# A change to a kernel

A Trainium2 kernel in raw Bass. Each change is traced through the code before it is run; then its result is given, and at the end why.

## The inputs

From the reference program:

~~~python
D_MODEL = 1024
BATCH = 1
SEQ = 128
DEPTH = 2
DEC_BATCH = 1
DEC_SEQ = 512
PAST_LEN = 128
GRID_W = 64
N_EVEN = (DEPTH + 1) // 2
N_ODD = DEPTH // 2
ADA_CHUNKS = 6
EPS = 1e-6
HY_WIDTH = D_MODEL // 2
HY_ORDER = 2
HY_BANDS = 16
HY_EMB = 1 + 2 * HY_BANDS
HY_FFN = 64
S5_WIDTH = D_MODEL // 2
S5_CH = 16
S5_GROUPS = S5_WIDTH // S5_CH
S5_P = 64
ML_WIDTH = D_MODEL
ML_HEADS = 8
ML_DH = ML_WIDTH // ML_HEADS
ML_CHUNK = 128
PK_HEADS = 8
PK_DQ = 256
PK_HALF = PK_DQ // 2
N_KEYS = 128
N_EXPERTS = N_KEYS * N_KEYS
PK_TOPK = 16
PEER_BLOCK = 128
kernel_name = 'hyena_s5_mlstm_peer_diffusion_step'
~~~

The reference program's inputs, by name, type and shape:

~~~text
x_prompt: float32 [1, 128, 1024]
x_sample: float32 [1, 512, 1024]
state_s5_re: float32 [1, 1, 2, 32, 64]
state_s5_im: float32 [1, 1, 2, 32, 64]
state_mlstm_C: float32 [1, 1, 2, 8, 128, 128]
state_mlstm_n: float32 [1, 1, 2, 8, 128]
state_mlstm_m: float32 [1, 1, 2, 8]
c: float32 [1, 1024]
c_ctx: float32 [1024]
norm_g: float32 [2, 2, 1024]
ada_w: float32 [2, 1024, 6144]
ada_b: float32 [2, 6144]
final_g: float32 [1024]
ev_w_in: float32 [1, 1024, 2048]
hy_conv_w: float32 [1, 3, 1536]
hy_conv_b: float32 [1, 1536]
hy_w1: float32 [1, 33, 64]
hy_b1: float32 [1, 64]
hy_w2: float32 [1, 64, 64]
hy_b2: float32 [1, 64]
hy_w3: float32 [1, 64, 2048]
hy_freq: float32 [1, 64]
hy_decay: float32 [1, 2048]
hy_bias: float32 [1, 2, 512]
s5_a_re: float32 [1, 2, 32, 64]
s5_a_im: float32 [1, 2, 32, 64]
s5_b_re: float32 [1, 2, 32, 64, 16]
s5_b_im: float32 [1, 2, 32, 64, 16]
s5_c_re: float32 [1, 2, 32, 16, 64]
s5_c_im: float32 [1, 2, 32, 16, 64]
s5_log_step: float32 [1, 2, 32]
s5_d: float32 [1, 512]
s5_glu_w: float32 [1, 512, 512]
s5_glu_b: float32 [1, 512]
ev_w_out: float32 [1, 1024, 1024]
od_w_in: float32 [1, 1024, 4128]
od_gate_b: float32 [1, 4, 8]
ml_conv_w: float32 [1, 3, 2048]
ml_conv_b: float32 [1, 2048]
ml_norm_g: float32 [1, 1024]
od_w_out: float32 [1, 1024, 1024]
pk_w_q: float32 [2, 1024, 2048]
pk_keys: float32 [2, 8, 2, 128, 128]
pk_u: float32 [2, 16384, 1024]
pk_v: float32 [2, 16384, 1024]
~~~

## The kernel

This version passes the check below. Parts that the changes do not touch are left out, as marked.

~~~python
import math
from contextlib import ExitStack, contextmanager
import numpy as np
import concourse.bass as bass
from concourse import mybir
F32 = mybir.dt.float32
U32 = mybir.dt.uint32
I32 = mybir.dt.int32
ALU = mybir.AluOpType
ACT = mybir.ActivationFunctionType
AX = mybir.AxisListType
P = 128
# ... lines 13 to 16 left out
TOK = CTX + LAT
# ... lines 18 to 32 left out
    def then(self, ins, mark=None):
        self.count(ins)
        self.settle(mark)
# ... lines 36 to 46 left out
        before, was = self.n, self.at
# ... lines 48 to 79 left out
def norm_modulate(nc, ps, X, H, HT, ident, mod, gain, layer, shift, scale):
    with stage(nc, "rows_in", "squared", "rooted", "dve_line", "h_ready", "turned",
# ... lines 82 to 96 left out
        def _(act):
# ... lines 98 to 103 left out
            for n in range(2 * NT):
                act.wait_ge(turned, n + 1)
                t, q = n // 2, n % 2
                act.activation(HT[:, 4 * q:4 * q + 4, t * P:(t + 1) * P],
                               ps[:, (n % 4) * HALF:(n % 4 + 1) * HALF].rearrange("p (k c) -> p k c", k=4),
                               ACT.Copy).then_inc(copied, 1)
# ... lines 110 to 174 left out
def experts(nc, T, ps, X, mod, gates, ident, layer):
    names = [f"row_in{b}" for b in range(RING)]
    blocks = [f"block_in{b}" for b in range(BLOCKS)]
    with stage(nc, "rows_in", "squared", "ms_ready", "rooted", "h_ready", "turned", "ht_out",
# ... lines 179 to 182 left out
               "g_free", "g_in", *names, *blocks) as (
            ctx, (rows_in, squared, ms_ready, rooted, h_ready, turned, ht_out, keys_in, block_used,
# ... lines 185 to 187 left out
                  own_dots, own_gelu, g_free, g_in, *rings)):
# ... lines 189 to 247 left out
        def _(sp):
# ... lines 249 to 263 left out
            for c in range(P):
# ... lines 265 to 275 left out
                if c == 5 * KEYS_A_GROUP:
                    sp.wait_ge(g_free, 1)
                    for g in range(2):
                        sp.dma_start(g_row[:, g, :], mod_row(mod, layer, g, 5)).then_inc(g_in, 16)
# ... lines 280 to 312 left out
        def _(act):
            def turned_out(n):
# ... lines 315 to 318 left out
                act.activation(out[:, 4 * half_:4 * half_ + 4, t * P:(t + 1) * P],
                               ps[:, at_:at_ + HALF].rearrange("p (k c) -> p k c", k=4),
                               ACT.Copy).then_inc(ht_out, 1)
            def queries(c):
# ... lines 323 to 326 left out
                act.activation(qc[c % 2][:, 0:DENSE], ps[:, at_:at_ + DENSE], ACT.Copy)
                act.activation(qc[c % 2][:, DENSE:TOK], ps[:, at_ + HALF:at_ + HALF + NR * P],
                               ACT.Copy).then_inc(q_out, 1)
# ... lines 330 to 338 left out
            def columns(z):
                act.wait_ge(cols_turned, z + 1)
                at_ = (4 + z % 2) * HALF
                act.activation(cols[:, z].rearrange("p a t -> p (a t)"), ps[:, at_:at_ + 3 * P],
                               ACT.Copy).then_inc(cols_out, 1)
# ... lines 344 to 356 left out
            def spread_tile(z):
                for g in range(z * P // 4, (z + 1) * P // 4):
# ... lines 359 to 365 left out
                    act.activation(staged[k % 2][:, :, 4 * part:4 * part + 4, :],
                                   ps[:, at_:at_ + HALF].rearrange("p (t g j) -> p g t j", t=4,
                                                                   j=KEYS_A_GROUP),
                                   ACT.Copy).then_inc(spread_out, 1)
# ... lines 370 to 504 left out
        def _(dve):
# ... lines 506 to 645 left out
            def own_rows(x):
# ... lines 647 to 676 left out
                dve.wait_ge(g_in, 32)
# ... lines 678 to 701 left out
HYF = 64
EMB = 33
# ... lines 704 to 711 left out
def start(nc, T, ps, X, ident, cond_s, mod, KC, KS, spare):
    blocks = MOD_FIRST // HALF
    with stage(nc, "cond_in", "small_in", "decay_in", "ada_in0", "ada_in1", "x_in", "bias_in",
# ... lines 715 to 717 left out
               "dve_line", "act_line") as (
            ctx, (cond_in, small_in, decay_in, ada_in0, ada_in1, x_in, bias_in, dft_in, ident_set,
                  cond_ready, ada_used, rows_added, mod_out, x_ready, layer_done, args_ready,
                  sines_done, taps_raw, env_done, taps_done, ab_ready, sq_done, sums_done, rooted,
                  sqrt_done, dft_done, dft_out, dve_line, act_line)):
# ... lines 723 to 725 left out
        w1 = buf(ctx, nc, "hy_w1", [EMB, HYF])
# ... lines 727 to 749 left out
        def _(sp):
            for dst, src in ((z, "hy_z"), (w1, "hy_w1"), (w2, "hy_w2"), (col, "hy_cols"),
# ... lines 752 to 779 left out
        def _(pe):
# ... lines 781 to 793 left out
            sine_layer(w1, z)
# ... lines 795 to 831 left out
        def _(act):
            line = Line(act, act_line)
# ... lines 834 to 846 left out
            for n in range(4 * NT):
# ... lines 848 to 852 left out
                act.activation((KC, KS)[n // 2 % 2][:, n // 4, n % 2, :], ps[:, at:at + HALF],
                               ACT.Copy).then_inc(dft_out, 1)
# ... lines 855 to 914 left out
    line.then(dve.scalar_tensor_tensor(out=arg[:], in0=turn[:], scalar=-hi, in1=arg[:],
                                       op0=ALU.mult, op1=ALU.add))
    line.then(dve.scalar_tensor_tensor(out=arg[:], in0=turn[:], scalar=-(TWO_PI - hi),
                                       in1=arg[:], op0=ALU.mult, op1=ALU.add))
# ... lines 919 to 928 left out
def even_inputs(nc, T, ps, HT, VG, US, ident, mats, bias, mats_in):
    hyena, blocks = 3 * HYW // P, 16
    with stage(nc, "w_in0", "w_in1", "used", "x_out", "x_used", "taps_in", "conv_done", "turned",
# ... lines 932 to 987 left out
        def _(act):
            def drain(i, b, OUT, n):
                act.wait_ge(used, 2 * i + (b + 1))
                act.activation(OUT[:, n, CTX:TOK], ps[:, 2 * b * HALF:2 * b * HALF + LAT],
                               ACT.Copy)
                act.activation(OUT[:, n, 0:CTX], ps[:, (2 * b + 1) * HALF:(2 * b + 1) * HALF + CTX],
                               ACT.Copy).then_inc(x_out, 1)
            def place(i, b):
                act.wait_ge(turned, 2 * i + (b + 3))
                act.activation(VG[:, :, bass.ds(i * (2 * P) + b * P, P)],
                               ps[:, (4 + 2 * b) * HALF:(4 + 2 * b) * HALF + TOK]
                               .rearrange("p (t c) -> p t c", c=P), ACT.Copy).then_inc(vg_out, 1)
# ... lines 1000 to 1007 left out
            for b in range(2):
                drain(hyena // 2, b, US, b)
                place(hyena // 2 - 1, b)
            for b in range(2):
                drain(hyena // 2 + 1, b, US, 2 + b)
# ... lines 1013 to 1026 left out
def hyena_convolve(nc, ps, VG, KC, KS, MIXT, ident, mats, bias, mats_in):
    with stage(nc, "angles", "mixed", "lines", "z_ready", "turned", "out_done",
# ... lines 1029 to 1076 left out
        def _(act):
            for t in range(NT):
                act.wait_ge(turned, t + 1)
                at = (6 + t % 2) * HALF
                act.activation(MIXT[:, 0:4, t * P:(t + 1) * P], ps[:, at:at + HALF]
                               .rearrange("p (m c) -> p m c", c=P), ACT.Copy).then_inc(out_done, 1)
# ... lines 1083 to 1108 left out
PAIRS = 16
# ... lines 1110 to 1116 left out
    one(dve.scalar_tensor_tensor(out=y, in0=n, scalar=-0.693359375, in1=x, op0=ALU.mult, op1=ALU.add))
    one(dve.scalar_tensor_tensor(out=y, in0=n, scalar=0.693359375 - math.log(2.0), in1=y,
                                 op0=ALU.mult, op1=ALU.add))
# ... lines 1120 to 1128 left out
def s5(nc, T, ps, US, G, ident, out_re, out_im, cond_s, mod):
    with stage(nc, "par_in", "d_in", "dve_line", "act_line", "pool_line", "bd_ready", "bt_raw",
# ... lines 1131 to 1133 left out
            ctx, (par_in, d_in, dve_line, act_line, pool_line, bd_ready, bt_raw, bt_ready, bu_done,
# ... lines 1135 to 1144 left out
        par = buf(ctx, nc, "s5_par", [P, 5, 2 * PAIRS])
# ... lines 1146 to 1154 left out
        w1 = buf(ctx, nc, "s5_w1", [P, 2 * PAIRS])
# ... lines 1156 to 1158 left out
        fr = buf(ctx, nc, "s5_fr", [P, 2 * PAIRS])
        fi = buf(ctx, nc, "s5_fi", [P, 2 * PAIRS])
        whole = buf(ctx, nc, "s5_exponent", [P, 2 * PAIRS], I32)
        quarter = buf(ctx, nc, "quarter_turn", [P, 1])
        steps = buf(ctx, nc, "steps", [P, 2, TOK])
        dcol = buf(ctx, nc, "s5_d", [P, 4])
        Bd = buf(ctx, nc, "s5_Bd", [P, 2, 2, 4, 2 * S5C])
        Cd = buf(ctx, nc, "s5_Cd", [P, 3, 2, 4, 2 * S5C])
        BT = buf(ctx, nc, "s5_BT", [P, 2, 2, P])
        cur = buf(ctx, nc, "s5_cur", [P, 3, 2, 4])
        turns = buf(ctx, nc, "s5_turns_cur", [P, 3, 2, 4])
        k_t = buf(ctx, nc, "s5_whole", [P, TOK])
        lo_t = buf(ctx, nc, "s5_rest", [P, TOK])
        ang = buf(ctx, nc, "s5_angle", [P, 2, TOK])
        ang_abs = buf(ctx, nc, "s5_angle_abs", [P, TOK])
        trig = buf(ctx, nc, "s5_trig", [P, 2, 2, TOK])
        g_in = buf(ctx, nc, "s5_g_in", [P, 4, TOK])
        g = buf(ctx, nc, "s5_g", [P, 2, TOK])
        prod = buf(ctx, nc, "s5_prod", [P, 2, 4, TOK])
        st = buf(ctx, nc, "s5_states", [P, 2, 2, PAIRS])
        ucur = buf(ctx, nc, "s5_u", [P, TOK])
        dnow = buf(ctx, nc, "s5_d_cur", [P, 1])
        block = ctx.enter_context(nc.Block())
        BU = (slice(0, TOK), slice(1024, 1024 + TOK))
        Y0 = 4 * HALF
        BT0 = 6 * HALF
        ADA0 = 7 * HALF
        SCALE = 6.283185
        def block_units(a, m):
            return a.rearrange("p c (d k) -> p c d k", d=2)[:, :, :, bass.ds(m * 4, 4)]
        @block.sync
        def _(sp):
            for dst, src in ((par, "s5_par"), (B, "s5_B"), (C, "s5_C"), (dcol, "s5_d")):
                sp.dma_start(dst[:], T[src]).then_inc(par_in, 16)
            sp.dma_start(steps[:], T["s5_steps"].partition_broadcast(P)).then_inc(d_in, 16)
            def ada_load(n, b):
                sp.dma_start(ada[:, b, :], T["ada_rest"][n]).then_inc(ada_in[b], 16)
                sp.dma_start(ada_b[:, b, :], T["ada_b"][:, bass.ds(n * MOD_W + MOD_FIRST, MOD_W)]
                             ).then_inc(ada_in[b], 16)
            def ada_store(n, b):
                sp.wait_ge(ada_copied, n + 2)
                sp.dma_start(mod[:, bass.ds(n * MOD_W + MOD_FIRST, MOD_W)], rows[:, b, :]
                             ).then_inc(mod_out[b], 16)
            for b in range(2):
                ada_load(b, b)
            with sp.Fori(0, MOD_BLOCKS // 2 - 1) as i:
                for b in range(2):
                    sp.wait_ge(ada_used, i * 2 + (b + 1))
                    ada_load(i * 2 + (b + 2), b)
                    ada_store(i * 2 + b, b)
            for b in range(2):
                ada_store(MOD_BLOCKS - 2 + b, b)
                sp.wait_ge(mod_out[b], 16 * MOD_BLOCKS // 2 + 16)
            sp.wait_ge(y_done, 8)
            for part, out in ((0, out_re), (1, out_im)):
                sp.dma_start(out.rearrange("d (k g) s -> (g s) d k", g=2), st[:, part],
                             allow_slow_non_contiguous=True).then_inc(states_out, 16)
            sp.wait_ge(states_out, 32)
        @block.gpsimd
        def _(pool):
            line = Line(pool, pool_line)
            pool.wait_ge(d_in, 16)
            pool.wait_ge(bd_ready, 1)
            with line.loop(0, 4, 1 + UNITS * 7) as m:
                line.then(pool.tensor_copy(turns[:], block_units(hl, m)), mark)
                for u in range(UNITS):
                    q, d = u // 2, u % 2
                    b = u % 2
                    both, hi, lo = (turns[:, c, d, q:q + 1] for c in range(3))
                    s, a = steps[:, d, :], ang[:, b, :]
                    line.then(pool.tensor_scalar(k_t[:], s, both, ROUND, ALU.mult, ALU.add), mark)
                    wait_apart(pool, turn_used, m * UNITS + (u + 1), mark)
                    line.then(pool.tensor_scalar(k_t[:], k_t[:], 1.0, -ROUND, ALU.mult, ALU.add), mark)
                    line.then(pool.tensor_scalar(a, s, hi, 0.0, ALU.mult, ALU.add), mark)
                    line.then(pool.tensor_scalar(lo_t[:], s, lo, 0.0, ALU.mult, ALU.add))
                    line.then(pool.tensor_tensor(a, a, k_t[:], ALU.subtract))
                    line.then(pool.tensor_tensor(a, a, lo_t[:], ALU.add), mark)
                    line.then(pool.tensor_scalar(a, a, 0.5, -0.5, ALU.min, ALU.max))
                    pool.sem_inc(turn_set, 1)
        @block.scalar
# ... lines 1239 to 1244 stand in the diff
            act.sem_inc(turn_used, 2)
            act.sem_inc(ada_copied, 1)
            for b in range(2):
                act.sem_inc(mod_out[b], 16)
            def ada_copy(m, u):
                b = u % 2
                act.wait_ge(ada_used, m * UNITS + (u + 1))
                act.wait_ge(mod_out[b], m * (16 * UNITS // 2) + 16 * (u // 2 + 1))
                act.activation(rows[:, b, :], ps[0:2, ADA0:ADA0 + MOD_W], ACT.Copy
                               ).then_inc(ada_copied, 1)
            with line.loop(0, 4, UNITS + 1) as m:
                for u in range(UNITS):
                    b = u % 2
                    act.wait_ge(turn_set, m * UNITS + (u + 1))
                    act.wait_ge(trig_used, m * UNITS + (u + 1))
                    line.then(act.activation(ang_abs[:], ang[:, b, :], ACT.Abs))
                    act.activation(trig[:, b, 1, :], ang[:, b, :], ACT.Sin, scale=SCALE
                                   ).then_inc(trig_set, 1)
                    act.activation(trig[:, b, 0, :], ang_abs[:], ACT.Sin, bias=quarter[:],
                                   scale=-SCALE).then_inc(trig_set, 1)
                    act.wait_ge(trig_set, m * (2 * UNITS) + (2 * u + 2))
                    act.sem_inc(turn_used, 1)
                    if u == 0:
                        act.wait_ge(bt_raw, m + 1)
                        line.then(act.activation(BT[:, :, :, :].rearrange("p a b n -> p (a b n)"),
                                                 ps[:, BT0:BT0 + 4 * P], ACT.Copy))
                        act.sem_inc(bt_ready, 1)
                    ada_copy(m, u)
            act.wait_ge(y_done, 8)
            act.activation(G[:], G[:], ACT.Gelu_apprx_tanh).then_inc(y_out, 1)
            act.wait_ge(y_out, 1)
        @block.tensor
        def _(pe):
            def bu(m, u):
                q, d = u // 2, u % 2
                pe.wait_ge(bu_used, m * UNITS + (u + 1))
                rows = slice(32 * q, 32 * q + 32)
                for part in range(2):
                    at = BU[part].start
                    for c0, c1 in ((0, HALF), (HALF, TOK)):
                        mm = pe.matmul(ps[:, at + c0:at + c1], BT[rows, d, part, :],
                                       ucur[rows, c0:c1], start=True, stop=True)
                mm.then_inc(bu_done, 1)
            def readout(m, u):
                q, d = u // 2, u % 2
                pe.wait_ge(prod_set, m * UNITS + (u + 1))
                for j, c in enumerate((0, 1, 2, 2)):
                    for c0, c1 in ((0, HALF), (HALF, TOK)):
                        mm = pe.matmul(ps[32 * q:32 * q + 32, Y0 + c0:Y0 + c1],
                                       Cd[:, c, d, q, :], prod[:, u % 2, j, c0:c1],
                                       start=(d == 0 and j == 0), stop=(d == 1 and j == 3))
                mm.then_inc(prod_used, 1)
            def ada_rows(m, u):
                b = u % 2
                pe.wait_ge(ada_in[b], m * (32 * UNITS // 2) + 32 * (u // 2 + 1))
                pe.wait_ge(ada_copied, m * UNITS + (u + 1))
                for k in range(KD):
                    pe.matmul(ps[0:2, ADA0:ADA0 + MOD_W], cond_s[:, k, :],
                              ada[:, b, k * MOD_W:(k + 1) * MOD_W], start=(k == 0), stop=False)
                pe.matmul(ps[0:2, ADA0:ADA0 + MOD_W], ones[:], ada_b[:, b, :],
                          start=False, stop=True).then_inc(ada_used, 1)
            pe.wait_ge(ones_set, 1)
            with pe.Fori(0, 4) as m:
                pe.wait_ge(bd_ready, m + 2)
                for d in range(2):
                    for part in range(2):
                        at = BT0 + (2 * d + part) * P
                        mm = pe.transpose(ps[:, at:at + P],
                                          Bd[:, d, part].rearrange("p q c -> p (q c)"), ident[:])
                mm.then_inc(bt_raw, 1)
                pe.wait_ge(bt_ready, m + 1)
                for u in range(UNITS):
                    bu(m, u)
                    ada_rows(m, u)
                    if u:
                        readout(m, u - 1)
                readout(m, UNITS - 1)
        @block.vector
        def _(dve):
            line = Line(dve, dve_line)
            one = line.then
            tt, ts = dve.tensor_tensor, dve.tensor_scalar
            dve.memset(ones[:], 1.0).then_inc(ones_set, 1)
            dve.memset(Bd[:], 0.0)
# ... lines 1329 to 1334 stand in the diff
            one(tt(phi[:], par[:, 1, :], dt[:], ALU.mult))
            one(ts(phi[:], phi[:], 1.0 / TWO_PI, None, ALU.mult))
            one(ts(w1[:], phi[:], ROUND, None, ALU.add))
            one(ts(w1[:], w1[:], ROUND, None, ALU.subtract))
            one(tt(phi[:], phi[:], w1[:], ALU.subtract))
            one(ts(w2[:], phi[:], 1536.0, None, ALU.add))
            one(ts(hl[:, 1, :], w2[:], 1536.0, None, ALU.subtract))
# ... lines 1342 to 1348 stand in the diff
            one(tt(w1[:], par[:, 0, :], par[:, 0, :], ALU.mult))
            one(tt(w2[:], par[:, 1, :], par[:, 1, :], ALU.mult))
            one(tt(w1[:], w1[:], w2[:], ALU.add))
            one(dve.reciprocal(w1[:], w1[:]))
            one(tt(fr[:], lr[:], par[:, 0, :], ALU.mult))
            one(tt(w2[:], li[:], par[:, 1, :], ALU.mult))
            one(tt(fr[:], fr[:], w2[:], ALU.add))
            one(tt(fr[:], fr[:], w1[:], ALU.mult))
            one(tt(fi[:], li[:], par[:, 0, :], ALU.mult))
            one(tt(w2[:], lr[:], par[:, 1, :], ALU.mult))
            one(tt(fi[:], fi[:], w2[:], ALU.subtract))
            one(tt(fi[:], fi[:], w1[:], ALU.mult))
            wide = [P, 2 * PAIRS, S5C]
            fr_w, fi_w = (f[:, :].unsqueeze(2).to_broadcast(wide) for f in (fr, fi))
            one(tt(Bb[:, 0], B[:, 0], fr_w, ALU.mult))
            one(tt(tmpB[:], B[:, 1], fi_w, ALU.mult))
            one(tt(Bb[:, 0], Bb[:, 0], tmpB[:], ALU.subtract))
            one(tt(Bb[:, 1], B[:, 1], fr_w, ALU.mult))
            one(tt(tmpB[:], B[:, 0], fi_w, ALU.mult))
            one(tt(Bb[:, 1], Bb[:, 1], tmpB[:], ALU.add))
            one(dve.tensor_copy(C3[:, 0], C[:, 0]))
            one(ts(C3[:, 1], C[:, 0], -1.0, None, ALU.mult))
            one(ts(C3[:, 2], C[:, 1], -1.0, None, ALU.mult))
            dve.sem_inc(trig_used, 2)
            dve.sem_inc(bu_used, 1)
            dve.wait_ge(d_in, 16)
            with line.loop(0, 4, 10 * UNITS + 2) as m:
                for n, (src, dst) in enumerate(((Bb, Bd), (C3, Cd))):
                    for part in range(2 + n):
                        for gr in range(2):
                            half = slice(64 * gr, 64 * gr + 64)
                            view = src[half, part].rearrange("p (d k) j -> p d k j", d=2)
                            to = dst[half, :, part] if n == 0 else dst[half, part]
                            dve.tensor_copy(to[:, :, :, S5C * gr:S5C * gr + S5C],
                                            view[:, :, bass.ds(m * 4, 4), :])
                dve.tensor_copy(ucur[:, :].unsqueeze(1), US[:, bass.ds(m, 1), :])
                dve.tensor_copy(cur[:, 0:1], block_units(r[:, :].unsqueeze(1), m))
                one(dve.tensor_copy(cur[:, 1:3], block_units(par[:, 3:5, :], m)))
                dve.sem_inc(bd_ready, 1)
                for u in range(UNITS):
                    q, d, b = u // 2, u % 2, u % 2
                    cos, sin = trig[:, b, 0, :], trig[:, b, 1, :]
                    way = (lambda a: a) if d == 0 else (lambda a: a[:, ::-1])
                    bre, bim = way(ps[:, BU[0]]), way(ps[:, BU[1]])
                    dve.wait_ge(bu_done, m * UNITS + (u + 1))
                    dve.wait_ge(trig_set, m * (2 * UNITS) + (2 * u + 2))
                    line.count(tt(g_in[:, 0], bre, cos, ALU.mult))
                    first_pair = line.count(tt(g_in[:, 1], bim, sin, ALU.mult))
                    line.count(tt(g_in[:, 2], bim, cos, ALU.mult))
                    second_pair = line.count(tt(g_in[:, 3], bre, sin, ALU.mult))
                    line.settle(upto=first_pair)
                    re_in = line.count(tt(g_in[:, 0], g_in[:, 0], g_in[:, 1], ALU.add))
                    line.settle(upto=second_pair)
                    dve.sem_inc(bu_used, 1)
                    im_in = line.count(tt(g_in[:, 2], g_in[:, 2], g_in[:, 3], ALU.subtract))
                    scanned = []
                    for part, ready in ((0, re_in), (1, im_in)):
                        line.settle(upto=ready)
                        for a, z, cached in SEGMENTS[d]:
                            first = cur[:, 1 + part, d, q:q + 1] if cached else 0.0
                            ins = dve.tensor_tensor_scan(
                                g[:, part, a:z], cur[:, 0, d, q:q + 1].to_broadcast([P, z - a]),
                                g_in[:, 2 * part, a:z], first, ALU.mult, ALU.add)
                        scanned.append(line.count(ins))
                    if u >= 2:
                        dve.wait_ge(prod_used, m * UNITS + (u - 1))
                    for part in range(2):
                        line.settle(upto=scanned[part])
                        for j, f in ((0, cos), (2, sin)) if part == 0 else ((1, sin), (3, cos)):
                            ins = tt(way(prod[:, b, j, :]), g[:, part, :], f, ALU.mult)
                    one(ins)
                    dve.sem_inc(prod_set, 1)
                    dve.sem_inc(trig_used, 1)
                    last = CTX - 1 if d == 0 else 0
                    one_st = [prod[:, b, j, last:last + 1].unsqueeze(1) for j in range(4)]
                    at = bass.ds(m * 4 + q, 1)
                    tt(st[:, 0, d:d + 1, at], one_st[0], one_st[1], ALU.subtract)
                    one(tt(st[:, 1, d:d + 1, at], one_st[2], one_st[3], ALU.add))
                dve.wait_ge(prod_used, m * UNITS + UNITS)
                dve.tensor_copy(dnow[:], dcol[:, bass.ds(m, 1)]).then_inc(y_done, 1)
# ... lines 1429 to 1470 left out
def project_out(nc, ps, MIXT, w, w_in, X, mod, layer, g_chunk):
    with stage(nc, "g_in", "mm_done", "bank_free", "dve_line") as (
            ctx, (g_in, mm_done, bank_free, dve_line)):
# ... lines 1474 to 1477 left out
        def _(sp):
            for g in range(2):
                sp.dma_start(g_row[:, g, :], mod_row(mod, layer, g, g_chunk)).then_inc(g_in, 16)
# ... lines 1481 to 1493 left out
        def _(dve):
            dve.wait_ge(g_in, 32)
# ... lines 1496 to 1509 left out
def mlstm_inputs(nc, T, ps, HT, ident, QK, VX, O, negM, COLS, KEEP, out_m):
# ... lines 1511 to 1514 left out
    with stage(nc, "in_done", "mm_done", "raw_ready", "abs_done", "e_ready", "ln_done", "x_ready",
# ... lines 1516 to 1625 left out
        def _(act):
# ... lines 1627 to 1633 left out
            def drain(i, c):
                act.wait_ge(used, 2 * i + (c + 1))
                act.activation(QK[:, bass.ds(2 * i + c, 1), CTX:TOK],
                               ps[:, LATB[c]:LATB[c] + LAT].unsqueeze(1), ACT.Copy)
                act.activation(QK[:, bass.ds(2 * i + c, 1), 0:CTX],
                               ps[:, CTXB[c]:CTXB[c] + CTX].unsqueeze(1), ACT.Copy
# ... lines 1640 to 1644 left out
            def values(i, place, silus):
                for g in range(2 * NT):
                    act.wait_ge(tok_done, i * (2 * NT) + (g + 1))
                    act.activation(place(i, g // NT, g % NT),
                                   ps[:, TOKB[g % 2]:TOKB[g % 2] + W2]
                                   .rearrange("p (h v) -> p h v", v=P), ACT.Copy
# ... lines 1651 to 1754 left out
def turn_keys(nc, ps, QK, KT, ident):
    with stage(nc, "turned", "out_done") as (ctx, (turned, out_done)):
# ... lines 1757 to 1769 left out
        def _(act):
            for n in range(2 * NT):
# ... lines 1772 to 1774 left out
                act.activation(KT[:, t, 4 * q:4 * q + 4, :], ps[:, at:at + HALF]
                               .rearrange("p (h v) -> p h v", v=P), ACT.Copy).then_inc(out_done, 1)
def mlstm_cells(nc, T, ps, QK, KT, VX, HM, negM, COLS, KEEP, ident, out_C, out_n):
    with stage(nc, "cn_in", "v_ones", "mask_line", "mask_done", "pair_set", "pair_copied",
# ... lines 1779 to 1834 left out
        def _(act):
            with act.Fori(0, pairs) as p:
                act.wait_ge(chunk_done, p * NT + 1)
                act.activation(q[:], QK[:, bass.ds(p * 2, 2), :], ACT.Copy, scale=float(P) ** -0.5)
                act.activation(k[:], QK[:, bass.ds(p * 2 + MLH, 2), :], ACT.Copy
                               ).then_inc(pair_copied, 1)
                act.wait_ge(pair_set, p + 1)
                for i in range(NT):
# ... lines 1843 to 1850 left out
                    for d in range(2):
                        for h in range(2):
                            ins = act.activation(share[:, i % 2, d, h, :], shared[:, d, h, :],
                                                 ACT.Copy, scale=col(2, i)[:, d, h:h + 1])
# ... lines 1855 to 1956 left out
def mlstm_finish(nc, T, ps, HM, O, MIXT, ident, w_out, w_out_in):
    with stage(nc, "g_in", "silu_done", "ms_ready", "rooted", "dve_line", "h_ready", "turned",
               "out_done") as (ctx, (g_in, silu_done, ms_ready, rooted, dve_line, h_ready, turned,
# ... lines 1960 to 1965 left out
        def _(sp):
            sp.dma_start(g[:], T["ml_norm_g"].partition_broadcast(P)).then_inc(g_in, 16)
            sp.dma_start(w_out[:], T["od_w_out"]).then_inc(w_out_in, 16)
        @block.scalar
        def _(act):
# ... lines 1971 to 1974 left out
            for n in range(2 * NT):
# ... lines 1976 to 1978 left out
                act.activation(MIXT[:, 4 * q:4 * q + 4, t * P:(t + 1) * P], ps[:, at:at + HALF]
                               .rearrange("p (k c) -> p k c", k=4), ACT.Copy).then_inc(out_done, 1)
        @block.vector
        def _(dve):
# ... lines 1983 to 1990 left out
            dve.wait_ge(g_in, 16)
# ... lines 1992 to 2009 left out
def finish(nc, T, X, out):
    with stage(nc, "g_in", "squared", "ms_ready", "rooted", "y_ready", "dve_line", "y_out") as (
            ctx, (g_in, squared, ms_ready, rooted, y_ready, dve_line, y_out)):
# ... lines 2013 to 2017 left out
        def _(sp):
            sp.dma_start(g[:], T["final_g"].partition_broadcast(P)).then_inc(g_in, 16)
# ... lines 2020 to 2032 left out
        def _(dve):
# ... lines 2034 to 2038 left out
            dve.wait_ge(g_in, 16)
# ... lines 2040 to 2042 left out
def trunk(nc, T, O):
# ... lines 2044 to 2046 left out
    with ExitStack() as ctx:
# ... lines 2048 to 2053 left out
        with ExitStack() as c1:
            MIXT = buf(c1, nc, "MIXT", [P, KD, TOK])
            US = buf(c1, nc, "US", [P, 4, TOK])
            with ExitStack() as c0:
# ... lines 2058 to 2065 left out
                with ExitStack() as c2:
# ... lines 2067 to 2069 left out
                    even_inputs(nc, T, ps, HT, VG, US, ident, mats, bias, mats_in)
                hyena_convolve(nc, ps, VG, KC, KS, MIXT, ident, mats, bias, mats_in)
            G = buf(c1, nc, "G", [P, 4, TOK])
            s5(nc, T, ps, US, G, ident, O["s5_re"], O["s5_im"], cond_s, mod)
# ... lines 2074 to 2198 left out
~~~

## The check

Each version is built for the chip and then run in the instruction-level simulator with its race detector on. The run must end, and the outputs must be finite and agree with the reference within bounds. A version can fail by a data race, a semaphore race, a deadlock, NaN or inf, wrong values, a read of memory that it has not written, or a refusal by the build. The simulator fills memory that was never written with NaN and refuses most reads of bytes that still belong to an earlier tile.

## Change 1, to the kernel above

~~~diff
--- before.py
+++ after.py
@@ -1239,6 +1239,7 @@
         def _(act):
             line = Line(act, act_line)
             act.wait_ge(bd_ready, 1)
+            line.then(act.activation(g[32:64, 0, 0:160], US[0:32, 0, 0:640:4], ACT.Copy))
             line.then(act.activation(w1[:], phi[:], ACT.Sin, scale=SCALE))
             line.then(act.activation(w2[:], phi[:], ACT.Abs))
             line.then(act.activation(w2[:], w2[:], ACT.Sin, bias=quarter[:], scale=-SCALE))
@@ -1329,6 +1330,14 @@
             dve.memset(Cd[:], 0.0)
             one(dve.memset(quarter[:], math.pi / 2))
             dve.wait_ge(par_in, 64)
+            dve.wait_ge(par_in, 64)
+            dve.wait_ge(d_in, 16)
+            one(dve.memset(prod[:], 0.0))
+            one(dve.memset(g_in[:], 0.0))
+            one(dve.tensor_copy(w1[32:64, 0:4], par[0:32, 0, 0:4]))
+            one(dve.tensor_copy(g_in[0:32, 0, 0:160], steps[96:128, 0, 0:640:4]))
+            one(dve.tensor_tensor(w1[64:128, 0:4], par[0:64, 0, 0:4], par[0:64, 1, 0:4], ALU.mult))
+            one(dve.tensor_tensor_scan(prod[:, 0].rearrange("p a t -> p (a t)"), prod[:, 0].rearrange("p a t -> p (a t)"), g_in.rearrange("p a t -> p (a t)"), 0.0, ALU.mult, ALU.add))
             exact_exp(dve, one, dt[:], par[:, 2, :], w1[:], w2[:], whole[:])
             one(tt(lr[:], par[:, 0, :], dt[:], ALU.mult))
             exact_exp(dve, one, r[:], lr[:], w1[:], w2[:], whole[:])
@@ -1342,7 +1351,7 @@
             one(tt(hl[:, 2, :], phi[:], hl[:, 1, :], ALU.subtract))
             one(dve.tensor_copy(hl[:, 0, :], phi[:]))
             dve.sem_inc(bd_ready, 1)
-            dve.wait_ge(act_line, 3)
+            dve.wait_ge(act_line, 4)
             one(tt(lr[:], r[:], w2[:], ALU.mult))
             one(tt(li[:], r[:], w1[:], ALU.mult))
             one(ts(lr[:], lr[:], -1.0, None, ALU.add))
~~~

### Trace

1. Hunks in order.
   - Hunk 1 (scalar queue): one `activation` Copy writes `g[32:64, 0, 0:160]` from `US[0:32, 0, 0:640:4]`. It is counted on `act_line`.
   - Hunk 2 (vector queue): a second `wait_ge(par_in, 64)`, a `wait_ge(d_in, 16)`, then six counted instructions. These are memsets of `prod` and `g_in`, two partition-shifted copies, a `tensor_tensor` into `w1[64:128, 0:4]`, and a scan over `prod[:, 0]` and `g_in`.
   - Hunk 3: the wait on `act_line` goes from 3 to 4.

2. Does the scalar queue still match the vector wait? Before the change the prologue showed three `line.then` calls (Sin, Abs, Sin) and a wait for 3. Now the order is Copy = 1, Sin = 2, Abs = 3, Sin = 4. `dve.wait_ge(act_line, 4)` therefore passes exactly when the last Sin into `w2` has completed. Had it stayed at 3, `w2` could have been read early; the constant moved with the count.

3. Could `act_line` reach 4 by other increments? Only the scalar line feeds it in the printed code. The next scalar increments come in the loop after `turn_set`, later in the same queue, and each `line.then` settles on its own instruction. The value 4 has one meaning.

4. Do the loop counts break? `with line.loop(0, 4, UNITS + 1)` counts per trip: UNITS Abs calls plus one BT copy. The vector loop has `10 * UNITS + 2`. Both bodies are untouched. The added calls raise only the count before the loops: one on scalar, six on vector. The printed fragment `before, was = self.n, self.at` shows the start taken from the running count; most of the rest of `Line` is left out. No other queue's printed code waits on `dve_line`.

5. Is the new scalar access to `g` ordered? The write follows `act.wait_ge(bd_ready, 1)` and is complete before `act_line` is 1. The vector queue first touches `g` in the `tensor_tensor_scan` of the main loop, after `wait_ge(act_line, 4)`. Its scans then cover `g` before the products read it, with `SEGMENTS[d]` as in the existing code. Stale Copy values do not reach an output.
   `US` was written by the `drain` calls of `even_inputs`, an earlier stage, and here it is only read. Its shape is `[P, 4, TOK]`. TOK is CTX + LAT, left out in numbers; SEQ or PAST_LEN 128 with DEC_SEQ 512 gives 640. The slice gives 160 columns, equal to the output's 160.

6. Are the vector sources loaded? `par` is one of four DMAs on `par_in`, 4 × 16 = 64, waited for in full. `steps` is the only DMA on `d_in`, 16, also waited for in full. The sync queue issues these five before any wait, so the added `d_in` wait cannot close a cycle. The later `wait_ge(d_in, 16)` passes at once.

7. Are same-engine dependencies closed? The Trainium skill's VectorE page warns that queue order leaves a read after write unsafe. Each addition is wrapped in `one`, which counts and settles. The `g_in` memset completes before the copy into `g_in[0:32, 0, 0:160]`, and both before the scan. `prod` is zeroed before the scan reads it.

8. Are the scan operands legal? `prod[:, 0]` flattens `[P, 4, TOK]` to 2560 columns, and `g_in` is `[P, 4, TOK]`, also 2560. Calling `rearrange` on a buffer without a slice also occurs in `block_units(hl, m)`. The argument order matches the existing scan. With in0 zero, each state is 0 × old + `g_in`, finite. Output equals in0 exactly, so no partial overlap arises. Later `prod[:, b, j, :]` is rewritten for j = 0..3 before use, and `g_in[:, 0..3]` likewise.

9. Do the shifted partitions offend? Copies go 0→32 with 32 rows and 96→0 with 32 rows; the product goes 0→64 with 64 rows. All starts are quadrant starts and none runs past 128. The VectorE hang needs two SBUF inputs starting in different quadrants. The product's inputs, `par[0:64, 0]` and `par[0:64, 1]`, both start at partition 0, and both scan inputs start at 0. No instruction qualifies.

10. Is `w1` damaged? Columns 0:4 get scratch values before `exact_exp` takes `w1[:]` as workspace. Its body is partly left out, but `w1` had no printed writer before that call, so the passing run could not depend on prior contents. Scalar's Sin into `w1` comes after `bd_ready`, long after these writes.

11. Weighing: no fault found. The riskiest access is the scalar write to `g`, closed by `dve.wait_ge(act_line, 4)`. Residual doubt lies in unseen `Line` code and the value of TOK. The forecast is a pass.

Verdict before the run: it passes the check (chance of passing: 93 in 100).

### Result

The version passed the check.

## Why change 1 passed

A near version read memory that it had not written, or went out of bounds:

~~~text
RuntimeError: Attempt to read data for sbuf tensor steps_0 (id: 79) accessed memory that's potentially conflicting with
  - VG_0 (line 72, 
~~~

From that version to this one:

~~~diff
--- before.py
+++ after.py
@@ -1331,4 +1331,8 @@
             one(dve.memset(quarter[:], math.pi / 2))
             dve.wait_ge(par_in, 64)
+            dve.wait_ge(par_in, 64)
+            dve.wait_ge(d_in, 16)
+            one(dve.memset(prod[:], 0.0))
+            one(dve.memset(g_in[:], 0.0))
             one(dve.tensor_copy(w1[32:64, 0:4], par[0:32, 0, 0:4]))
             one(dve.tensor_copy(g_in[0:32, 0, 0:160], steps[96:128, 0, 0:640:4]))
~~~

The weakest place was the new read `steps[96:128, 0, 0:640:4]` on the vector queue. `steps` is filled by one DMA that adds 16 to `d_in`, and `par_in` says nothing about it. The added `dve.wait_ge(d_in, 16)` stands before the copy, and the DMA skill page says the data has landed once the full 16 has arrived. That page and the code give the deciding rule.

The near version lacks the second `par_in` wait, the `d_in` wait and the two memsets. Its vector queue had then waited only for `par_in`; its own `d_in` wait comes later, before the main loop. The message names a read of `steps_0` whose bytes still conflict with `VG_0`, a tensor of an earlier stage. That fits a read before the `steps` DMA had written them.

The second `par_in` wait repeats the first. The memsets close another gap: the copy fills only `g_in[0:32, 0, 0:160]`, while the scan reads all of `g_in` and `prod[:, 0]`. Without them the scan would likely read unwritten or foreign bytes; no run shows this, since the near version stopped at `steps` first. `one` settles both memsets before the scan.

On a chip. No chip run of this version is shown, and a pass in the simulator leaves that open.

The trace in hindsight. Step 6 decided it: `steps` is the only DMA on `d_in`, waited for in full, and the sync queue issues its five loads before any wait. Step 7 closed the other half, the memsets ahead of the scan. Recounted: 4 × 16 = 64 for `par_in`, 640 / 4 = 160 columns, 4 × 640 = 2560 scan columns, six added vector instructions, four scalar ones before the loop. Step 11 ranked the scalar write to `g` as riskiest, while the near version failed at the `steps` read. Steps 4, 5 and 10 rested partly on left-out lines: `Line`, the value of TOK and the body of `exact_exp`. The pass settles these doubts for the simulator only.

To carry over. When a compute read of a DMA-loaded buffer is added earlier in a queue, check that something that proves that load complete, such as the full wait on that buffer's own semaphore, stands before the read, since a wait on the semaphore of loads issued before that buffer's load, or a later wait, does not cover it.
